# A change to a kernel

A Trainium2 kernel in raw Bass. Each change is traced through the code before it is run; then its result is given, and at the end why.

## The inputs

From the reference program:

~~~python
D_MODEL = 1024
BATCH = 1
SEQ = 512
DEPTH = 2
DEC_BATCH = 8
DEC_SEQ = 16
PAST_LEN = 512
CHUNK = 64
N_AB = (DEPTH + 1) // 2
N_ATT = DEPTH // 2
D_A = D_MODEL // 2
HEAD_A = 64
H_A = D_A // HEAD_A
DECAY_LORA = 64
AAA_LORA = 64
GATE_LORA = 128
A_COLS = 3 * D_A + DECAY_LORA + AAA_LORA + GATE_LORA
LNX_EPS = 64e-5
D_B = D_MODEL - D_A
GROUP_CH = 16
N_GROUPS = D_B // GROUP_CH
P_STATE = 64
AB_COLS = A_COLS + D_B
HEAD_DIM = 64
N_HEADS = D_MODEL // HEAD_DIM
N_KV = 4
GQ = N_HEADS // N_KV
WINDOW = 128
WIN_CHUNKS = WINDOW // CHUNK
WIN_BUF = min(WINDOW, PAST_LEN)
QKV_COLS = (N_HEADS + 2 * N_KV) * HEAD_DIM
SCALE = HEAD_DIM ** -0.5
D_FF = 4 * D_MODEL
RMS_EPS = 1e-6
kernel_name = 'hybrid_rwkv7_s5_swa_stream_step'
~~~

The reference program's inputs, by name, type and shape:

~~~text
x_prompt: float32 [1, 512, 1024]
x_sample: float32 [8, 16, 1024]
state_rwkv: float32 [1, 8, 8, 64, 64]
state_shift: float32 [1, 8, 1792]
state_ssm_re: float32 [1, 8, 32, 64]
state_ssm_im: float32 [1, 8, 32, 64]
cache_k: float32 [1, 8, 128, 4, 64]
cache_v: float32 [1, 8, 128, 4, 64]
norm_mix: float32 [2, 1024]
norm_ffn: float32 [2, 1024]
ab_w_in: float32 [1, 1024, 2304]
ab_mu: float32 [1, 1792]
rwkv_w0: float32 [1, 512]
rwkv_w2: float32 [1, 64, 512]
rwkv_a0: float32 [1, 512]
rwkv_a2: float32 [1, 64, 512]
rwkv_g2: float32 [1, 128, 512]
rwkv_k_k: float32 [1, 512]
rwkv_k_a: float32 [1, 512]
rwkv_r_k: float32 [1, 8, 64]
rwkv_lnx_w: float32 [1, 512]
rwkv_lnx_b: float32 [1, 512]
s5_lam_re: float32 [1, 32, 64]
s5_lam_im: float32 [1, 32, 64]
s5_log_dt: float32 [1, 32]
s5_b_re: float32 [1, 32, 64, 16]
s5_b_im: float32 [1, 32, 64, 16]
s5_c_re: float32 [1, 32, 16, 64]
s5_c_im: float32 [1, 32, 16, 64]
s5_d: float32 [1, 512]
s5_w_glu: float32 [1, 512, 512]
ab_w_out: float32 [1, 1024, 1024]
att_w_qkv: float32 [1, 1024, 1536]
att_q_norm: float32 [1, 64]
att_k_norm: float32 [1, 64]
att_sinks: float32 [1, 16]
att_w_out: float32 [1, 1024, 1024]
ffn_w1: float32 [2, 1024, 4096]
ffn_w2: float32 [2, 4096, 1024]
~~~

## The kernel

This version passes the check below. Parts that the changes do not touch are left out, as marked.

~~~python
from contextlib import ExitStack
import concourse.bass as bass
from concourse import mybir
F32 = mybir.dt.float32
F32R = mybir.dt.float32r
ALU = mybir.AluOpType
ACT = mybir.ActivationFunctionType
AX = mybir.AxisListType
P = 128
D = 1024
KT = D // P
NP_TOK, NB, ST = 512, 8, 16
T = NP_TOK + NB * ST
HALF = T // 2
NPAIR = 4
A_TILES = 14
# ... lines 17 to 23 left out
SLOT = 2048
# ... lines 25 to 31 left out
N_IN, N_OUT, N_FF, N_QKV = 9, 4, 8, 6
SLOTS = N_IN + N_OUT + 4 * N_FF + N_QKV + N_OUT + 4 * N_FF
# ... lines 34 to 54 left out
def hybrid_step(nc, xT, w, prm, cst, shift, w2a2, g2, wglu, bc5, h05, s0, ckT, cv, cko, cvo,
                y, o_shift, o_srw, o_prw, o_s5p, o_s5s, o_kv, o_ck, o_cv):
    with ExitStack() as ctx:
# ... lines 58 to 61 left out
        WR = sb("WR", [P, 2, SLOT])
# ... lines 63 to 74 left out
        WH = sb("WH", [P, 2, SLOT], F32R)
        WL = sb("WL", [P, 2, SLOT], F32R)
# ... lines 77 to 82 left out
        with ExitStack() as c3:
# ... lines 84 to 120 left out
            WG = WR[:, 0].rearrange("p (k c) -> p k c", k=4)
# ... lines 122 to 124 left out
                return Z[:, 4 + p, 0:T]
            def KAPPA(p):
                return Z[:, 8 + p, 0:T]
        with ExitStack() as c7:
            sb("OUT_HI", [P, 6, T], F32, c7)
            EEA = sb("EEA", [P, 2, T], F32, c7)
            sb("OUT_LO", [P, 6, T], F32, c7)
            KSA = sb("KSA", [P, 2, NB, KEYS], F32, c7)
            Q = sb("Q", [P, 8, T], F32, c7)
            KR = sb("KR", [P, 2, T], F32, c7)
            VP = sb("VP", [P, 2, CH + T], F32, c7)
            KD = sb("KD", [P, 4, NP_TOK], F32, c7)
            sb("REST", [P, 2 * KT * T - 8 * T - 2 * T - 2 * (CH + T) - 4 * NP_TOK], F32, c7)
            KSB = sb("KSB", [P, 1, NB, KEYS], F32, c7)
            EEB = sb("EEB", [P, 2, T], F32, c7)
        XF = X[:, :, :].rearrange("p k t -> p (k t)")
        UC = XF[:, 0:2560].rearrange("p (a g c) -> p a g c", a=4, g=8)
        CLA = XF[:, 2560:3712].rearrange("p (i j t c) -> p i j t c", i=2, j=4, t=L5 + 1)
        TOE = XF[:, 3712:4736].rearrange("p (g c) -> p g c", g=8)
        GS5 = XF[:, 4736:4864]
        BBP = XF[:, 4864:5120].rearrange("p (i j c) -> p i j c", i=2, j=4)
        UD, YD = [nc.dram_tensor(n, (4, P, T), F32, kind="Internal").ap() for n in ("u_rows", "y_rows")]
        GD = nc.dram_tensor("g_rows", (4, P, P), F32, kind="Internal").ap()
        VS = XF[:, 1024:3072].rearrange("p (n c) -> p n c", n=NB)
        VW = XF[:, 3072:5120].rearrange("p (n c) -> p n c", n=NCH)
        PT = VP[:, :, :].rearrange("p i t -> p (i t)")[:, 0:1024].rearrange("p (g q) -> p g q", g=8)
        XD = nc.dram_tensor("x_spill", (P, KT, T), F32, kind="Internal").ap()
        sc_flat = SC[:, 2:4].rearrange("p a t -> p (a t)")
        RQ = sc_flat[:, 1024:1104].rearrange("p (k c) -> p k c", k=4)
        SM = sc_flat[:, 1104:1200].rearrange("p (u a g) -> p u a g", u=2, a=6)
        SPL = CS[:, C_PS * P:C_PS * P + 256]
        QS = sc_flat[:, 0:1024].rearrange("p (k b c) -> p k b c", k=4, b=NB)
        QSV = sc_flat[:, 0:1024].rearrange("p (k b a t) -> p k b a t", k=4, b=NB, a=2)
        def CL(j5):
            return CLB if j5 % 2 else CLA
        def KS(kv):
            return KSA[:, kv % 2] if kv < 3 else KSB[:, 0]
        def ee(i):
            return (EEA if i < N_EARLY else EEB)[:, i % 2]
        def o_tiles(i, x):
            kv, t = i // KV_UNITS, i % KV_UNITS
            return PS[:, 7, 0:256].rearrange("p (a q) -> p a q", a=2), x[:, 2 * kv:2 * kv + 2, t * P:(t + 1) * P]
        def LO(p):
            return Z[:, 4 + p, 0:T]
        def LC(p):
            return Z[:, 8 + p, 0:T]
        LS, ARS = O0, [AR2, AR1]
        def prm_col(name, i=0):
            return PR[:, PRM[name][0] + i:PRM[name][0] + i + 1]
        def prm_cols(name):
            return PR[:, PRM[name][0]:PRM[name][0] + PRM[name][1]]
        def cstt(i):
            return CS[:, i * P:(i + 1) * P]
        IDN, ONES, BD = cstt(C_ID), cstt(C_ONE), cstt(C_BD)
        I64 = CS[:, C_I64:C_I64 + 64]
        RST = CS[:, C_RST:C_RST + T]
        RSTD = CS[:, C_RST:C_RST + T]
        ROWM = CS[:, C_ROW:C_ROW + 4]
        MASK16 = CS[:, C_M16:C_M16 + 16]
        def half_mask(at):
            return CS[:, at:at + 64]
        def prompt_cols(ap2d):
            return ap2d[:, 0:NP_TOK].rearrange("p (c t) -> p t c", t=L5)
        def sample_cols(ap2d, h):
            return ap2d[:, NP_TOK:T].rearrange("p (b h t) -> p h t b", h=2, t=L5)[:, h]
        def sem(name):
            return ctx.enter_context(nc.semaphore(name))
        params_in, cst_in, rst_in = sem("params_in"), sem("cst_in"), sem("rst_in")
        x_in = [sem(f"x_in{k}") for k in range(KT)]
        w_in = [sem("w_in0"), sem("w_in1")]
        w_split = sem("w_split")
        wh_in = [sem("wh_in0"), sem("wh_in1")]
        unit_done = sem("unit_done")
        unit_evac = sem("unit_evac")
        sq_added = sem("sq_added")
        sq_ready, norm_sum, rms_ready = sem("sq_ready"), sem("norm_sum"), sem("rms_ready")
        xn_hi, xn_lo = sem("xn_hi"), sem("xn_lo")
        h_hi, h_lo = sem("h_hi"), sem("h_lo")
        dve_seq, act_seq = sem("dve_seq"), sem("act_seq")
        u_relayout = [sem(f"u_relayout{a}") for a in range(4)]
        ud_out = [sem(f"ud_out{a}") for a in range(4)]
        glu_w_in, s5_in = sem("glu_w_in"), sem("s5_in")
        yd_out, y_relayout = sem("yd_out"), [sem(f"y_relayout{a}") for a in range(4)]
        s5_arg, s5_fn = sem("s5_arg"), sem("s5_fn")
        m1t_ready, m1_transposed, m1_ready = sem("m1t_ready"), sem("m1_transposed"), sem("m1_ready")
        bb_ready, bbp_ready, cl_ready = sem("bb_ready"), sem("bbp_ready"), sem("cl_ready")
        g5_done, gs5_evac, gd_out, toe_in = sem("g5_done"), sem("gs5_evac"), sem("gd_out"), sem("toe_in")
        xs_done, xs_evac, hs_ready = sem("xs_done"), sem("xs_evac"), sem("hs_ready")
        y5_done, g_sq, g_arg, g_tanh, g_out = sem("y5_done"), sem("g_sq"), sem("g_arg"), sem("g_tanh"), sem("g_out")
        glu_done, glu_tanh, glu_out = sem("glu_done"), sem("glu_tanh"), sem("glu_out")
        z_edge, zl_ready, lora_w_in, s0_in = sem("z_edge"), sem("zl_ready"), sem("lora_w_in"), sem("s0_in")
        srw_stored, prw_stored = sem("srw_stored"), sem("prw_stored")
        ln_inv, ln_spread, ln_scaled = sem("ln_inv"), sem("ln_spread"), sem("ln_scaled")
        rwkv_zeros, bonus_in = sem("rwkv_zeros"), sem("bonus_in")
        mixed, lora_act, wa_done, wa_act = sem("mixed"), sem("lora_act"), sem("wa_done"), sem("wa_act")
        kk_sq, kk_sum, kk_norm = sem("kk_sq"), sem("kk_sum"), sem("kk_norm")
        kk_inv, kk_spread, b_ready, bk_ready = sem("kk_inv"), sem("kk_spread"), sem("b_ready"), sem("bk_ready")
        pool_seq, g2_in = sem("pool_seq"), sem("g2_in")
        cs_ready, decay_exp, feat_ready = sem("cs_ready"), sem("decay_exp"), sem("feat_ready")
        bonus_sum, bonus_ready = sem("bonus_sum"), sem("bonus_ready")
        tr_done, tok_ready, gram_done, gm_ready = sem("tr_done"), sem("tok_ready"), sem("gram_done"), sem("gm_ready")
        lv_done, u0_done, u0_ready = sem("lv_done"), sem("u0_done"), sem("u0_ready")
        lx_done, xm_ready, lt_done = sem("lx_done"), sem("xm_ready"), sem("lt_done")
        tt_first, tt_ready = sem("tt_first"), sem("tt_ready")
        au_done, au_ready, ro_done, rt_ready, o0_ready = (sem("au_done"), sem("au_ready"), sem("ro_done"),
                                                          sem("rt_ready"), sem("o0_ready"))
        um_ready, gh_done, gh_ready = sem("um_ready"), sem("gh_done"), sem("gh_ready")
        gs_done, gs_ready, se_done, se_ready = sem("gs_done"), sem("gs_ready"), sem("se_done"), sem("se_ready")
        st_done, st_ready = sem("st_done"), sem("st_ready")
        oo_done, o_ready, ln_sum, oc_ready, ln_sq, ln_sd, ab_out = (sem("oo_done"), sem("o_ready"), sem("ln_sum"),
                                                                   sem("oc_ready"), sem("ln_sq"), sem("ln_sd"),
                                                                   sem("ab_out"))
        qk_inv, qk_spread = sem("qk_inv"), sem("qk_spread")
        qk_sq, qk_sum, qk_rms, qk_ready = sem("qk_sq"), sem("qk_sum"), sem("qk_rms"), sem("qk_ready")
        v_pad, kd_ready, cache_in, vw_tr, vw_ready = (sem("v_pad"), sem("kd_ready"), sem("cache_in"), sem("vw_tr"),
                                                      sem("vw_ready"))
        qs_ready, ks_ready, ks_in = sem("qs_ready"), sem("ks_ready"), sem("ks_in")
        x_spilled = sem("x_spilled")
        sc_done, sm_sub, sm_exp, sm_p = sem("sc_done"), sem("sm_sub"), sem("sm_exp"), sem("sm_p")
        pt_tr, pt_ready, pv_done, o_hi, o_lo = sem("pt_tr"), sem("pt_ready"), sem("pv_done"), sem("o_hi"), sem("o_lo")
        stored = sem("stored")
        AO = N_IN + N_OUT + 4 * N_FF + N_QKV
        block = ctx.enter_context(nc.Block())
        def sequencer(eng, s):
            n = [0]
            def o(ins):
                n[0] += 1
                ins.then_inc(s, 1)
                eng.wait_ge(s, n[0])
            return o
        stages, at = {}, 0
        for name, n in (("in", N_IN), ("out", N_OUT), ("up00", N_FF), ("dn00", N_FF), ("up01", N_FF), ("dn01", N_FF),
                        ("qkv", N_QKV), ("ao", N_OUT), ("up10", N_FF), ("dn10", N_FF), ("up11", N_FF), ("dn11", N_FF)):
            stages[name] = (at, n)
            at += n
        assert at == SLOTS
        def unit0(name):
            return 2 * stages[name][0]
        def end_unit(name):
            return 2 * sum(stages[name])
        NORM_UNIT = {1: lambda k: unit0("out") + k + 1, 2: lambda k: unit0("dn01") + 2 * k + 2,
                     3: lambda k: unit0("ao") + k + 1}
        NORM_AT = {0: 0, 1: 2, 2: 3, 3: 4}
        GROUPS = [(0, 1), (2, 3), (4,)]
        BANK = [0, 2, 4]
        LEVELS = [5, 5, 3]
        LV_PAIR = sum(LEVELS)
        TOK_ORDER, TOK_BANK = [4, 0, 1, 2, 3], [4, 5, 4, 5, 4]
        NST = NCH - 1
        def place(t):
            return (t // 2, t % 2, 2) if t < 4 else (2, 0, 1)
        def gm_at(t, hh, a):
            g, i, n = place(t)
            return 1024 * g + 256 * (hh * n + i) + 64 * a
        def tt_at(t, a, hh):
            g, i, n = place(t)
            return 512 * g + 256 * i + 128 * a + 64 * hh
        def xm_at(t, hh):
            g, i, n = place(t)
            return 256 * g + 128 * i + 64 * hh
        def group_tokens(ap2d, g):
            t0, n = GROUPS[g][0], len(GROUPS[g])
            return ap2d[:, t0 * P:(t0 + n) * P].rearrange("p (i c k) -> p i c k", c=2, k=64)
        def group_banks(g, at):
            n = len(GROUPS[g])
            return PS[:, BANK[g]:BANK[g] + 2, at:at + 64 * n].rearrange("p c (i k) -> p i c k", k=64)
        def wa_bank(p, low):
            return 2 * low if p == 0 else 6
        def kk_bank(p):
            return 5 if p == 0 else 7
        def kk_back_bank(p):
            return 0 if p == 0 else 6
        def bonus_bank(p):
            return 2 if p == 0 else 6
        def ln_bank(p):
            return 4 if p == NPAIR - 1 else 6
        def active(l):
            return [g for g in range(3) if LEVELS[g] > l]
        def lvn(p, l, g):
            return p * LV_PAIR + sum(len(active(m)) for m in range(l)) + active(l).index(g)
        @block.sync
        def _(sp):
            for k in range(KT):
                if k == 1:
                    sp.dma_start(PR[:, :], prm).then_inc(params_in, 16)
                    sp.dma_start(WR[:, 0], w[0]).then_inc(w_in[0], 16)
                sp.dma_start(X[:, k], xT[:, k]).then_inc(x_in[k], 16)
            sp.dma_start(CS[:, 0:C_RST], cst[:, 0:C_RST]).then_inc(cst_in, 16)
            sp.dma_start(WR[:, 1], w[1]).then_inc(w_in[1], 16)
            def load(i):
                for r in range(2):
                    sp.wait_ge(w_split, 4 * i + (2 * r - 2))
                    sp.dma_start(WR[:, r], w[bass.ds(2 * i + r, 1)].rearrange("a p c -> p (a c)")).then_inc(w_in[r], 16)
            def load_in(n):
                sp.wait_ge(w_split, 2 * n - 2)
                sp.dma_start(WR[:, n % 2], w[n]).then_inc(w_in[n % 2], 16)
            def toeplitz(j5):
                sp.wait_ge(gs5_evac, j5 + 1)
                sp.dma_start(GD[j5], GS5).then_inc(gd_out, 16)
                sp.wait_ge(gd_out, 16 * (j5 + 1))
                if j5 > 0:
                    sp.wait_ge(y5_done, j5)
                rows = GD[j5].rearrange("(g c) x -> c g x", c=16)
                for n in range(L5):
                    sp.dma_start(TOE[16 * (7 - n):16 * (8 - n), :, 16 * n:P], rows[:, :, 0:P - 16 * n]).then_inc(toe_in, 16)
            load_in(2)
            load_in(3)
            load_in(4)
            load_in(5)
            toeplitz(0)
            load_in(6)
            load_in(7)
            toeplitz(1)
            toeplitz(2)
            load_in(8)
            toeplitz(3)
            load_in(9)
            sp.wait_ge(w_split, 2 * N_IN)
            sp.dma_start(WG, wglu).then_inc(glu_w_in, 16)
            for a in range(4):
                sp.wait_ge(g_out, a + 1)
                sp.dma_start(YD[a], UC[:, a].rearrange("p g c -> p (g c)")).then_inc(yd_out, 16)
                sp.wait_ge(yd_out, 16 * (a + 1))
            for a in range(4):
                rows = YD[a].rearrange("(t c) (g n) -> g c t n", c=16, g=8)
                for g in range(8):
                    sp.dma_start(UF[16 * g:16 * g + 16, a], rows[g]).then_inc(y_relayout[a], 16)
            for k in range(KT):
                sp.dma_start(X[:, k], xT[:, k]).then_inc(x_in[k], 16)
            sp.wait_ge(glu_done, 4)
            sp.dma_start(WR[:, 0], w[N_IN + 1]).then_inc(w_in[0], 16)
            sp.wait_ge(w_split, 2 * N_IN + 2)
            sp.dma_start(WR[:, 1], w[N_IN + 2]).then_inc(w_in[1], 16)
            with sp.Fori((N_IN + 3) // 2, SLOTS // 2) as i:
                load(i)
            if SLOTS % 2:
                sp.wait_ge(w_split, 2 * (SLOTS - 2))
                sp.dma_start(WR[:, 0], w[SLOTS - 1]).then_inc(w_in[0], 16)
        @block.gpsimd
        def _(pool):
            def wslot(i):
                return w[i] if isinstance(i, int) else w[bass.ds(i, 1)].rearrange("a p c -> p (a c)")
            def split(r, k, reused):
                if reused:
                    pool.wait_ge(unit_done, 4 * k + (2 * r - 2))
                pool.dma_start(WH[:, r], wslot(2 * k + r)).then_inc(wh_in[r], 16)
                pool.wait_ge(w_in[r], 16 * k + 16)
                pool.wait_ge(wh_in[r], 16 * k + 16)
                nc.gpsimd.tensor_tensor(WL[:, r], WR[:, r], WH[:, r].bitcast(F32), ALU.subtract).then_inc(w_split, 2)
            o = sequencer(pool, pool_seq)
            gt, M, A, S_ = nc.gpsimd.tensor_tensor, ALU.mult, ALU.add, ALU.subtract
            def mix(tile, dst):
                zp = Z[:, tile, 1 + NP_TOK:ZW].rearrange("p (b t) -> p b t", b=NB)
                ds_ = dst[:, NP_TOK:T].rearrange("p (b t) -> p b t", b=NB)
                gt(dst[:, 0:NP_TOK], Z[:, tile, 0:NP_TOK], Z[:, tile, 1:1 + NP_TOK], S_)
                o(gt(ds_, zp[:, :, 0:ST], zp[:, :, 1:1 + ST], S_))
                o(gt(dst, dst, prm_col("mu", tile).broadcast_to((P, T)), M))
                gt(dst[:, 0:NP_TOK], dst[:, 0:NP_TOK], Z[:, tile, 1:1 + NP_TOK], A)
                return gt(ds_, ds_, zp[:, :, 1:1 + ST], A)
            def beta_kappa(p):
                pool.wait_ge(b_ready, p + 1)
                pool.wait_ge(decay_exp, p + 1)
                gt(BETA, TP[:, 3], TP[:, 1], M).then_inc(bk_ready, 1)
                gt(KAPPA(p), RKV[:, 1], TP[:, 1], M).then_inc(bk_ready, 1)
            def masked(a, src):
                four = (P, 4, 2, 64)
                return gt(TM3[:, a].rearrange("p b (h k) -> p b h k", h=2), src.unsqueeze(1).broadcast_to(four),
                          ROWM.unsqueeze(2).unsqueeze(3).broadcast_to(four), M).then_inc(um_ready, 1)
            def rwkv():
                pool.wait_ge(mixed, 2)
                mix(0, RKV[:, 0])
                mix(8, RKV[:, 2]).then_inc(mixed, 1)
                pool.wait_ge(y5_done, 4)
                pool.wait_ge(stored, 16 * 5)
                pool.wait_ge(mixed, 3)
                nc.gpsimd.memset(SG[:, 0], 0.0).then_inc(rwkv_zeros, 1)
                beta_kappa(0)
                for p in range(NPAIR):
                    pool.wait_ge(tr_done, 5 * p + 5)
                    if p + 1 < NPAIR:
                        pool.wait_ge(bonus_ready, p + 1)
                        mix(4 + p + 1, RKV[:, 1]).then_inc(mixed, 1)
                        mix(p + 1, RKV[:, 0])
                        mix(8 + p + 1, RKV[:, 2]).then_inc(mixed, 1)
                    pool.wait_ge(tok_ready, 5 * p + 1)
                    masked(0, TOK[:, 4, 0].rearrange("p (h k) -> p h k", h=2))
                    masked(2, TOK[:, 4, 2].rearrange("p (h k) -> p h k", h=2))
                    pool.wait_ge(au_ready, 3 * p + 1)
                    masked(1, AU[:, 4, :, 1])
                    if p + 1 < NPAIR:
                        beta_kappa(p + 1)
# ... lines 416 to 425 stand in the diff
            split(1, N_IN // 2, True)
            with pool.Fori(N_IN // 2 + 1, SLOTS // 2) as i:
                for r in range(2):
                    split(r, i, True)
            if SLOTS % 2:
                split(0, SLOTS // 2, True)
        @block.tensor
        def _(pe):
            mm, tr = nc.tensor.matmul, nc.tensor.transpose
            def norm(L):
                if L == 0:
                    pe.wait_ge(cst_in, 16)
                pe.wait_ge(sq_added, (KT - 1) * (L + 1))
                for h in range(2):
                    last = mm(PS[:, 4 + h, 0:HALF], ONES, SC[:, 3, h * HALF:(h + 1) * HALF], start=True, stop=True)
                last.then_inc(norm_sum, 1)
            def xn_wait(n):
                def wait(k):
                    pe.wait_ge(xn_hi, n * KT + k + 1)
                    pe.wait_ge(xn_lo, n * KT + k + 1)
                return wait
            def slot_as_ready(name, xh, xl, kt, wait, order, L=None):
                s0 = stages[name][0]
                pe.wait_ge(w_split, 2 * s0 + 2)
                wh = WH[:, s0 % 2].rearrange("p (k c) -> p k c", k=kt)
                wl = WL[:, s0 % 2].rearrange("p (k c) -> p k c", k=kt)
                if s0 > 0:
                    pe.wait_ge(unit_evac, 2 * s0)
                for n, k in enumerate(order):
                    wait(n)
                    for j in range(2):
                        for h in (range(2) if kt == KT else [j]):
                            out = PS[:, 2 * j + (h if kt == KT else 0), 0:HALF]
                            cols = slice(h * HALF, (h + 1) * HALF)
                            wc = slice(j * P, (j + 1) * P) if kt == KT else slice(0, P)
                            mm(out, wh[:, k, wc], xh[:, k, cols], start=(n == 0), stop=False)
                            mm(out, wh[:, k, wc], xl[:, k, cols], start=False, stop=False)
                            last = mm(out, wl[:, k, wc], xh[:, k, cols], start=False, stop=(n == kt - 1))
                        if n == kt - 1:
                            last.then_inc(unit_done, 1)
                    if L is not None and n == (KT - 1 if L == 0 else 2):
                        norm(L)
            def slot(name, i, u, xh, xl, kt, first=None, between=None):
                s0 = stages[name][0]
                par = (s0 + u) % 2
                pe.wait_ge(w_split, 2 * i + 2 * (s0 + 1))
                wh = WH[:, par].rearrange("p (k c) -> p k c", k=kt)
                wl = WL[:, par].rearrange("p (k c) -> p k c", k=kt)
                for j in range(2):
                    bank = first[j] if first else 2 * j
                    if name == "in" and i == 2:
                        pe.wait_ge(unit_evac, j + 1)
                    elif bank < 4:
                        pe.wait_ge(unit_evac, 2 * i + (2 * s0 + j - 1))
                    if bank == 4:
                        pe.wait_ge(rms_ready, 1)
                    for h in (range(2) if kt == KT else [j]):
                        out = PS[:, bank + (h if kt == KT else 0), 0:HALF]
                        cols = slice(h * HALF, (h + 1) * HALF)
                        wc = slice(j * P, (j + 1) * P) if kt == KT else slice(0, P)
                        for k in range(kt):
                            mm(out, wh[:, k, wc], xh[:, k, cols], start=(k == 0), stop=False)
                            mm(out, wh[:, k, wc], xl[:, k, cols], start=False, stop=False)
                            last = mm(out, wl[:, k, wc], xh[:, k, cols], start=False, stop=(k == kt - 1))
                            if h == 1 and k == kt - 1 and between:
                                last.then_inc(unit_done, 1)
                            if between:
                                between(48 * j + 24 * h + 3 * k + 3)
                    if not between:
                        last.then_inc(unit_done, 1)
            def stage(name, xh, xl, kt, wait=None, order=None, L=None):
                if wait:
                    slot_as_ready(name, xh, xl, kt, wait, order or range(kt), L)
                    slot(name, 1, 1, xh, xl, kt)
                with pe.Fori(1 if wait else 0, stages[name][1] // 2) as i:
                    for u in range(2):
                        slot(name, 2 * i + u, u, xh, xl, kt)
            def s5_transposes(j5):
                pe.wait_ge(m1t_ready, j5 + 1)
                if j5 > 0:
                    pe.wait_ge(gs5_evac, j5)
                    pe.wait_ge(xs_evac, 2 * j5)
                for ri in range(2):
                    for j in range(4):
                        last = tr(PS[:, 4 + ri, j * P:(j + 1) * P], M1T[:, ri, j], IDN)
                    last.then_inc(m1_transposed, 1)
            def s5_ends(j5):
                pe.wait_ge(u_relayout[j5], 16 * L5)
                pe.wait_ge(m1_ready, 2 * j5 + 2)
                for ri in range(2):
                    for j in range(4):
                        for g in range(2):
                            q = slice(64 * g, 64 * g + 64)
                            last = mm(PS[q, 4 + ri, j * NC5:(j + 1) * NC5], M1[:, ri, j, q], UC[:, j5, 4 * g + j],
                                      start=True, stop=True)
                    last.then_inc(xs_done, 1)
            def s5_kernel(j5):
                pe.wait_ge(cl_ready, j5 + 1)
                pe.wait_ge(bbp_ready, j5 + 1)
                pe.wait_ge(xs_evac, 2 * j5 + 1)
                for j in range(4):
                    for ri in range(2):
                        last = mm(PS[32 * j:32 * j + 32, 4, 0:P], BBP[:, ri, j],
                                  CL(j5)[:, ri, j, 0:L5].rearrange("p t c -> p (t c)"), start=(ri == 0), stop=(ri == 1))
                last.then_inc(g5_done, 1)
            def s5_y(j5):
                pe.wait_ge(toe_in, 16 * L5 * (j5 + 1))
                pe.wait_ge(hs_ready, j5 + 1)
                if j5 > 0:
                    pe.wait_ge(g_out, j5)
                for j in range(4):
                    for g in range(2):
                        q, out = slice(64 * g, 64 * g + 64), PS[:, 6 + g, j * NC5:(j + 1) * NC5]
                        mm(out, TOE[:, 2 * j + g], UC[:, j5, 4 * g + j], start=True, stop=False)
                        for ri in range(2):
                            last = mm(out, CL(j5)[q, ri, j, 1:1 + L5].rearrange("p t c -> p (t c)"), HS[q, ri, j],
# ... lines 542 to 986 left out
            def ao_part(j, ks):
                s0 = stages["ao"][0]
                wh = WH[:, s0 % 2].rearrange("p (k c) -> p k c", k=KT)
                wl = WL[:, s0 % 2].rearrange("p (k c) -> p k c", k=KT)
                wc = slice(j * P, (j + 1) * P)
                for k in ks:
# ... lines 993 to 998 left out
                    if k == KT - 1:
                        last.then_inc(unit_done, 1)
            def qkv_attention():
# ... lines 1002 to 1007 left out
                pe.wait_ge(w_split, 2 * AO + 2)
# ... lines 1009 to 1034 left out
                with pe.Fori(1, N_OUT // 2) as i:
# ... lines 1036 to 1049 left out
            for i in range(2, N_IN):
# ... lines 1051 to 1061 left out
        def _(act):
# ... lines 1063 to 1148 left out
            def in_stage():
# ... lines 1150 to 1177 left out
                act.wait_ge(unit_evac, 2 * N_IN)
# ... lines 1179 to 1233 left out
            def tiles(p):
# ... lines 1235 to 1247 left out
                act.dma_start(S0[:, :, :], s0[p]).then_inc(s0_in, 16)
# ... lines 1249 to 1293 left out
            def hidden(name, hidx):
                u0, b = unit0(name), FF_TILES * hidx
                if hidx % 2 == 1:
                    act.wait_ge(unit_done, u0)
                act.wait_ge(unit_evac, u0)
                with act.Fori(0, FF_TILES // 2) as i:
# ... lines 1300 to 1352 left out
            def qkv_attention():
# ... lines 1354 to 1369 left out
                for q in range(UNITS + 1):
# ... lines 1371 to 1385 left out
                    if q == 15:
                        act.wait_ge(unit_done, end_unit("qkv"))
# ... lines 1388 to 1417 left out
        def _(dve):
# ... lines 1419 to 1421 left out
            M, A, S_ = ALU.mult, ALU.add, ALU.subtract
# ... lines 1423 to 1426 left out
            def norm_low(L, n, k):
# ... lines 1428 to 1431 left out
                stt(xl[:, k], X[:, k], prm_col("g", 8 * L + k), xh[:, k].bitcast(F32), M, S_).then_inc(xn_lo, 1)
# ... lines 1433 to 1436 left out
            def evac_in(u):
                dve.wait_ge(unit_done, u + 1)
# ... lines 1439 to 1463 left out
            def cmul(outs, a, b, tmp):
# ... lines 1465 to 1468 left out
                for r_out, i_out, pick in outs:
                    tt(r_out, pick(tmp[0]), pick(tmp[1]), S_)
# ... lines 1471 to 1509 left out
            def s5_inputs():
# ... lines 1511 to 1522 left out
                o(tt(s[14], s[14], s[15], S_))
# ... lines 1524 to 1546 left out
            def s5_powers(j5):
# ... lines 1548 to 1559 left out
                tt(m1t[0], t[0], t[1], S_)
                tt(m1t[1], t[2], t[3], A).then_inc(m1t_ready, 1)
                dve.wait_ge(m1t_ready, j5 + 1)
            def s5_outs(j5):
# ... lines 1564 to 1575 left out
                tt(CL(j5)[:, 0].rearrange("p j t c -> p (j t c)"), TM[:, 0, 0:n], TM[:, 1, 0:n], S_)
                stt(CL(j5)[:, 1].rearrange("p j t c -> p (j t c)"), TM[:, 2, 0:n], -1.0, TM[:, 3, 0:n], M, S_).then_inc(cl_ready, 1)
                dve.wait_ge(cl_ready, j5 + 1)
            def s5_kernel(j5):
                dve.wait_ge(g5_done, j5 + 1)
                if j5 > 0:
                    dve.wait_ge(gd_out, 16 * j5)
                stt(GS5[:, 0:16], MASK16, prm_col("d5", j5), PS[:, 4, 0:16], M, A)
                v.tensor_copy(GS5[:, 16:P], PS[:, 4, 16:P]).then_inc(gs5_evac, 1)
            def s5_samples(j5):
                pr = slice(4 * j5, 4 * j5 + 4)
                two = (P, 2, 4, NB)
                p8 = [PW[:, ri, pr, L5:L5 + 1].unsqueeze(1).broadcast_to(two) for ri in range(2)]
                a, b = [TM[:, 2 * i:2 * i + 2, 512:512 + 4 * NB].rearrange("p i (j b) -> p i j b", j=4) for i in range(2)]
                v.tensor_copy(HS[:, :, :, NCP:NCP + NB], HB[:, :, 0, pr])
                for h in range(2):
                    tt(a, HB[:, :, h, pr], p8[0], M)
                    o(tt(b, HB[:, :, h, pr], p8[1], M))
                    tt(a[:, 0], a[:, 0], b[:, 1], S_)
                    o(tt(a[:, 1], a[:, 1], b[:, 0], A))
                    xs = XS[:, :, :, NCP + h * NB:NCP + (h + 1) * NB]
                    if h == 0:
                        tt(HS[:, :, :, NCP + NB:NCP + 2 * NB], a, xs, A)
                    o(tt(HB[:, :, h + 1, pr], a, xs, A))
            def s5_states(j5):
                pr = slice(4 * j5, 4 * j5 + 4)
                both = (P, 2, 4, NCP)
                dve.wait_ge(xs_evac, 2 * j5 + 2)
                e = [ET[:, ri, pr].unsqueeze(1).broadcast_to(both) for ri in range(2)]
                a, b = [TM[:, 2 * i:2 * i + 2, 0:4 * NCP].rearrange("p i (j c) -> p i j c", j=4) for i in range(2)]
                x = XS[:, :, :, 0:NCP]
                tt(a, x, e[0], M)
                o(tt(b, x, e[1], M))
                tt(a[:, 0], a[:, 0], b[:, 1], A)
                o(tt(a[:, 1], a[:, 1], b[:, 0], S_))
                rho = RHO[:, :, :].rearrange("p j c -> p (j c)")
                for i in range(2):
                    last = v.tensor_tensor_scan(TM[:, 2 + i, 0:4 * NCP], rho, TM[:, i, 0:4 * NCP], 0.0, M, A)
                o(last)
                tt(a, b, e[0], M)
                o(tt(HS4, b, e[1], M))
                if j5 > 0:
                    dve.wait_ge(y5_done, j5)
                for ri, op in ((0, S_), (1, A)):
                    tt(HS[:, ri, :, 1:NCP], a[:, ri, :, 0:NCP - 1], HS4[:, 1 - ri, :, 0:NCP - 1], op)
                    tt(HE[:, ri, pr], a[:, ri, :, NCP - 1], HS4[:, 1 - ri, :, NCP - 1], op)
                s5_samples(j5)
                v.engine_nop().then_inc(hs_ready, 1)
            def mix(tile, dst):
                zp = Z[:, tile, 1 + NP_TOK:ZW].rearrange("p (b t) -> p b t", b=NB)
                ds_ = dst[:, NP_TOK:T].rearrange("p (b t) -> p b t", b=NB)
                tt(dst[:, 0:NP_TOK], Z[:, tile, 0:NP_TOK], Z[:, tile, 1:1 + NP_TOK], S_)
                o(tt(ds_, zp[:, :, 0:ST], zp[:, :, 1:1 + ST], S_))
                stt(dst[:, 0:NP_TOK], dst[:, 0:NP_TOK], prm_col("mu", tile), Z[:, tile, 1:1 + NP_TOK], M, A)
                return stt(ds_, ds_, prm_col("mu", tile), zp[:, :, 1:1 + ST], M, A)
            def mix_first():
                dve.wait_ge(unit_evac, 2 * N_IN)
                v.tensor_copy(ZL[:, :, 0:1], Z[:, :, NP_TOK:NP_TOK + 1])
                o(v.tensor_copy(ZL[:, :, 1:1 + NB], Z[:, :, 1 + NP_TOK:ZW].rearrange("p a (b t) -> p a b t", b=NB)[:, :, :, ST]))
                v.engine_nop().then_inc(zl_ready, 1)
                mix(12, TL[:, 0])
                mix(13, TL[:, 1]).then_inc(mixed, 1)
                mix(4, RKV[:, 1]).then_inc(mixed, 1)
            def gelu_arg(j5):
                dve.wait_ge(g_sq, j5 + 1)
                gq = GQ.rearrange("p i j c -> p i (j c)")
                stt(gq, gq, 1.0, PS[:, 6:8, 0:4 * NC5], A, M).then_inc(g_arg, 1)
            def gelu_out(j5):
# ... lines 1644 to 1649 stand in the diff
                v.memset(TOE[:, :, :], 0.0)
                o(v.memset(BBP[:, :, :, :], 0.0))
                next(tables)
                rstd(0)
                next(tables)
                next(tables)
                evac_in(0)
# ... lines 1657 to 1662 stand in the diff
                next(turns)
# ... lines 1664 to 1675 stand in the diff
                dve.wait_ge(ud_out[1], 16)
                o(v.memset(HS[:, :, :, 0:1], 0.0))
# ... lines 1678 to 1683 stand in the diff
                s5_powers(2)
                gelu_arg(0)
# ... lines 1686 to 1701 stand in the diff
                gelu_arg(2)
                s5_kernel(3)
                gelu_out(2)
                evac_in(15)
                s5_states(3)
                gelu_arg(3)
                evac_in(16)
                gelu_out(3)
                evac_in(17)
                mix_first()
            def glu(j):
                dve.wait_ge(glu_tanh, j + 1)
                stt(GO[j], GO[j], 1.0, UF[:, j].rearrange("p t c -> p (t c)"), A, M).then_inc(glu_out, 1)
            def decay_sums(p):
                T1, T2, T3 = [TP[:, a] for a in range(3)]
                dve.wait_ge(wa_act, 2 * p + 1)
                if p > 0:
                    dve.wait_ge(bk_ready, 2 * p)
                else:
                    dve.wait_ge(rst_in, 16)
                o(ts(T1, T3, 1.0, -0.5 * EXPM05, A, M))
                o(v.tensor_tensor_scan(T2, RST, T1, 0.0, M, A))
                tt(T1, T2, T1, S_).then_inc(cs_ready, 1)
            def rates(p):
                K, T4 = RKV[:, 1], TP[:, 3]
                dve.wait_ge(wa_act, 2 * p + 2)
                dve.wait_ge(mixed, 2 * p + 3)
                o(ts(T4, T4, 0.5, 0.5, M, A))
                ts(KAPPA(p), K, prm_col("k_k", p), None, M)
                o(ts(BETA, T4, -1.0, prm_col("k_a", p), A, M))
                o(stt(K, BETA, 1.0, K, A, M))
            def bonus_terms(p):
                stt(BO[p % 2], RKV[:, 0], prm_col("r_k", p), RKV[:, 1], M, M).then_inc(bonus_in, 1)
            def kk_inverse(p):
                dve.wait_ge(kk_norm, p + 1)
                o(ts(KN[:, 0:10], KN[:, 0:10], 1e-12, None, ALU.max))
                o(v.reciprocal(KN[:, 0:10], KN[:, 0:10]))
                v.tensor_copy(TP[:, 4].rearrange("p (a c) -> p a c", c=64),
                              KN[:, 0:10].unsqueeze(2).broadcast_to((P, 10, 64))).then_inc(kk_inv, 1)
            def kk_scale(p):
                T4, T5, bank = TP[:, 3], TP[:, 4], kk_back_bank(p)
                dve.wait_ge(kk_spread, p + 1)
                o(tt(T5, PS[:, bank:bank + 2, :].rearrange("p a c -> p (a c)")[:, 0:T], KAPPA(p), M))
                tt(T4, T5, T4, M).then_inc(b_ready, 1)
            def reads_in(p):
                T1, T3, T5 = TP[:, 0], TP[:, 2], TP[:, 4]
                if p == 0:
                    dve.wait_ge(rwkv_zeros, 1)
                dve.wait_ge(decay_exp, p + 1)
                five = lambda ap: ap.rearrange("p (a t) -> p a t", a=5)
                stt(ARS[p % 2][:, :, 0], five(T5), -1.0, five(T1), M, M)
                o(tt(ARS[p % 2][:, :, 1], five(RKV[:, 0]), five(T3), M))
                v.tensor_copy(PEND[:, p % 2, 0:NCH], T3[:, CH - 1:NP_TOK:CH])
                v.tensor_copy(PEND[:, p % 2, NCH:NCH + NB], T3[:, NP_TOK + ST - 1:T:ST]).then_inc(feat_ready, 1)
            def bonus(p):
                dve.wait_ge(bonus_sum, p + 1)
                tt(h2(BO[p % 2]), halves(bonus_bank(p)), h2(RKV[:, 2]), M).then_inc(bonus_ready, 1)
            def finish_1(p):
                dve.wait_ge(oo_done, p + 1)
                dve.wait_ge(o0_ready, p + 1)
                tt(h2(LO(p)), halves(6), h2(O0), A).then_inc(o_ready, 1)
            def finish_2(p):
                dve.wait_ge(ln_sum, 3 * p + 1)
                stt(h2(LC(p)), halves(ln_bank(p)), -1.0 / 64, h2(LO(p)), M, A).then_inc(oc_ready, 1)
            def finish_3(p):
                dve.wait_ge(ln_sd, p + 1)
                o(v.reciprocal(KN[:, 10:20], KN[:, 10:20]))
# ... lines 1769 to 1945 left out
            def ab_low(k):
                dve.wait_ge(xn_hi, KT + AB_ORDER.index(k) + 1)
                if k < 4:
                    tt(XLB[:, k], Z[:, k, 0:T], XHB[:, k].bitcast(F32), S_).then_inc(xn_lo, 1)
                else:
                    hi = XHB[:, k].bitcast(F32)
                    stt(prompt_cols(XLB[:, k]), GO5[k - 4][:, :, 0:NCP], 0.25, prompt_cols(hi), M, S_)
                    for h in range(2):
                        last = stt(sample_cols(XLB[:, k], h), GO5[k - 4][:, :, NCP + h * NB:NCP + (h + 1) * NB], 0.25,
                                   sample_cols(hi, h), M, S_)
                    last.then_inc(xn_lo, 1)
            def add_tiles(name, L):
                dve.wait_ge(unit_evac, unit0(name))
                for k in range(KT):
                    u = unit0(name) + k
                    dve.wait_ge(unit_done, u + 1)
# ... lines 1962 to 1968 left out
            def add_halves_norm(name, L):
                u0 = unit0(name)
                dve.wait_ge(unit_evac, u0)
                for k in range(KT):
                    for j in range(2):
                        dve.wait_ge(unit_done, u0 + 2 * k + j + 1)
# ... lines 1975 to 1977 left out
            def add_halves(name):
                u0 = unit0(name)
                dve.wait_ge(unit_evac, u0)
                with dve.Fori(0, KT) as i:
                    for j in range(2):
                        dve.wait_ge(unit_done, 2 * i + (u0 + j + 1))
                        xk = X[:, bass.ds(i, 1), j * HALF:(j + 1) * HALF].rearrange("p a t -> p (a t)")
                        tt(xk, PS[:, 2 * j, 0:HALF], xk, A).then_inc(unit_evac, 1)
            def hidden(name, hidx):
                u0, b = unit0(name), FF_TILES * hidx
                with dve.Fori(0, FF_TILES // 2) as i:
                    for j in range(2):
                        dve.wait_ge(unit_done, 2 * i + (u0 + j + 1))
# ... lines 1991 to 1993 left out
                        tt(HL[:, m].rearrange("p a t -> p (a t)"), SC[:, 2 + j],
                           HH[:, m].rearrange("p a t -> p (a t)").bitcast(F32), S_).then_inc(h_lo, 1)
# ... lines 1996 to 2010 left out
            def qkv_evac(j):
                u0, tile = unit0("qkv"), QKV_TILES[j]
                dve.wait_ge(unit_done, u0 + j + 1)
# ... lines 2014 to 2023 left out
            def new_keys(kv):
                if kv == 2:
                    dve.wait_ge(sc_done, KV_UNITS)
                if kv == 3:
                    dve.wait_ge(unit_done, end_unit("qkv"))
# ... lines 2029 to 2045 left out
            def less_max(i):
# ... lines 2047 to 2059 left out
                tt(sm[2], sm[1], sink, S_).then_inc(sm_sub, 1)
# ... lines 2061 to 2066 left out
            def out_low(i):
# ... lines 2068 to 2070 left out
                tt(dst, ps, hi.bitcast(F32), S_).then_inc(o_lo, 1)
            def qkv_attention():
                dve.wait_ge(unit_done, unit0("qkv"))
# ... lines 2074 to 2156 left out
def kernel(**inputs):
# ... lines 2158 to 2172 left out
    w_in = up(np.concatenate([w_ab[:, :A_TILES * P], w_ab[:, A_TILES * P + order]], axis=1))[[6, 7, 8, 0, 2, 4, 1, 3, 5]]
    slots = [w_in, up(x["ab_w_out"][0][np.concatenate([np.arange(512), 512 + order])])]
# ... lines 2175 to 2199 left out
    s0 = x["state_rwkv"][0].reshape(NB, NPAIR, 2, 64, 64).transpose(1, 2, 4, 0, 3)
# ... lines 2201 to 2204 left out
    arrays = dict(
# ... lines 2206 to 2208 left out
        s0=s0.reshape(NPAIR, P, NB, 64), ckT=ckT, cv=cv[:, 64:].reshape(NB, 64, 256).transpose(1, 0, 2),
# ... lines 2210 to 2232 left out
~~~

## The check

Each version is built for the chip and then run in the instruction-level simulator with its race detector on. The run must end, and the outputs must be finite and agree with the reference within bounds. A version can fail by a data race, a semaphore race, a deadlock, NaN or inf, wrong values, a read of memory that it has not written, or a refusal by the build. The simulator fills memory that was never written with NaN and refuses most reads of bytes that still belong to an earlier tile.

## Change 1, to the kernel above

~~~diff
--- before.py
+++ after.py
@@ -416,10 +416,9 @@
             split(0, 0, False)
             split(1, 0, False)
             pool.wait_ge(cst_in, 16)
-            with pool.Fori(1, N_IN // 2) as i:
-                for r in range(2):
-                    split(r, i, True)
-            split(0, N_IN // 2, True)
+            for n in range(2, N_IN):
+                pool.wait_ge(unit_done, 2 * n - 2)
+                pool.dma_start(WH[:, n % 2], w[n]).then_inc(wh_in[n % 2], 16)
             rwkv()
             pool.wait_ge(gh_done, 2 * NPAIR)
             pool.wait_ge(ro_done, NPAIR)
@@ -1644,6 +1643,11 @@
                 dve.wait_ge(g_tanh, j5 + 1)
                 stt(UC[:, j5].rearrange("p (i j) c -> p i (j c)", i=2), GT.rearrange("p i j c -> p i (j c)"), 1.0,
                     PS[:, 6:8, 0:4 * NC5], A, M).then_inc(g_out, 1)
+            def low_part(n):
+                r, k = n % 2, n // 2
+                dve.wait_ge(w_in[r], 16 * k + 16)
+                dve.wait_ge(wh_in[r], 16 * k + 16)
+                tt(WL[:, r], WR[:, r], WH[:, r].bitcast(F32), S_).then_inc(w_split, 2)
             def in_stage(steps):
                 tables, inputs, turns = steps, s5_inputs(), s5_turns()
                 dve.wait_ge(xn_lo, KT)
@@ -1657,6 +1661,7 @@
                 next(turns)
                 next(tables)
                 evac_in(1)
+                low_part(2)
                 evac_in(2)
                 next(inputs)
                 next(inputs)
@@ -1664,12 +1669,14 @@
                 next(turns)
                 next(turns)
                 evac_in(3)
+                low_part(3)
                 evac_in(4)
                 s5_outs(0)
                 s5_powers(0)
                 evac_in(5)
                 next(turns)
                 next(turns)
+                low_part(4)
                 evac_in(6)
                 s5_powers(1)
                 next(turns)
@@ -1678,6 +1685,7 @@
                 o(v.memset(RHO[:, :, 0:1], 0.0))
                 evac_in(7)
                 s5_kernel(0)
+                low_part(5)
                 evac_in(8)
                 s5_states(0)
                 s5_outs(1)
@@ -1686,16 +1694,19 @@
                 evac_in(9)
                 gelu_out(0)
                 s5_kernel(1)
+                low_part(6)
                 evac_in(10)
                 s5_states(1)
                 evac_in(11)
                 s5_powers(3)
+                low_part(7)
                 evac_in(12)
                 s5_outs(2)
                 gelu_arg(1)
                 s5_kernel(2)
                 evac_in(13)
                 s5_states(2)
+                low_part(8)
                 evac_in(14)
                 gelu_out(1)
                 s5_outs(3)
~~~

### Trace

1. The diff, hunk by hunk.
   - Pool: the `Fori(1, N_IN // 2)` of `split` and `split(0, N_IN // 2, True)` go. For n = 2..8, Pool now only waits `unit_done >= 2n-2` and loads `WH[:, n % 2]`, incrementing `wh_in[n % 2]`.
   - DVE: a new `low_part(n)` waits on `w_in[r]` and `wh_in[r]`, writes `WL[:, r]` and increments `w_split` by 2.
   - DVE order: `low_part(2)` comes after `evac_in(1)`, 3 after 3, 4 after 5, 5 after 7 and `s5_kernel(0)`, 6 after 9, 7 after 11, 8 after 13.
   - `w_split` therefore has Pool as producer for slots 0 and 1, DVE for slots 2 to 8, and Pool again from slot 9.

2. Operands. `tt(WL[:, r], WR[:, r], WH[:, r].bitcast(F32), S_)` takes two SBUF inputs and an SBUF output, all [128, 2048] starting at partition 0. This is the subtraction that Pool did. VectorE reads and writes SBUF, and both inputs start in one quadrant, so the operands are legal.

3. DMA counts. For n = 2, r = 0, k = 1 the waits ask 32: slot 0 gave 16 and slot 2 gives 16. For n = 5, r = 1, k = 2 they ask 48, from slots 1, 3 and 5. For n = 8, k = 4 they ask 80, from slots 0, 2, 4, 6 and 8. Slot 9 in `split(1, 4, True)` asks 80 of `wh_in[1]`, from slots 1, 3, 5, 7 and 9. All counts agree.

4. Can `low_part(n)` overwrite WL while PE still reads slot n-2? It has no `unit_done` wait of its own. However, `wh_in` for slot n comes from a DMA issued after `pool.wait_ge(unit_done, 2 * n - 2)`. For n = 4 that is 6, so units 0 to 5 (slots 0 to 2) are done. The chain through the DMA orders the write after PE's reads.

5. Can the Pool load of `WH[:, n % 2]` overtake the DVE read of slot n-2? For n = 6, `unit_done >= 10` means slot 4 is finished. PE began slot 4 only at `w_split >= 10`, which counts DVE's `low_part(4)`. This is ordered once DVE is the only producer still adding.

6. Deadlock. `low_part(n)` needs `unit_done >= 2n-2`, and the `evac_in(2n-3)` before it already asks exactly that: `evac_in(7)` asks 8 for n = 5, `evac_in(13)` asks 14 for n = 8.
   - The WR loads: `load_in(6)` stands behind `toeplitz(0)`, which needs `gs5_evac >= 1`; `s5_kernel(0)` precedes `low_part(5)`. It also needs `w_split >= 10`, met after `low_part(4)`.
   - `load_in(8)` stands behind `toeplitz(2)`, which needs `gs5_evac >= 3` and `y5_done >= 2`. DVE passes `s5_kernel(2)` before `low_part(8)`, and `gelu_arg(1)` waits on `g_sq`, which follows the second y output in the pipeline; the ACT lines for it are left out.
   - No cycle appears in the printed lines.

7. Handoff back to Pool at slot 9. `rwkv()` starts with `pool.wait_ge(mixed, 2)`, and DVE gives that in `mix_first`, after `low_part(8)` in its queue. Pool's increment for slot 9 therefore comes after all of DVE's. `load_in(9)` asks `w_split >= 16`, slots 0 to 7, correct for reuse of `WR[:, 1]`.

8. Handoff from Pool to DVE at slot 2. What orders Pool's increment for slot 1 before DVE's increment for slot 2? Walk back from `low_part(2)`:
   - `evac_in(1)` waits `unit_done >= 2`, so slot 0 is done. Slot 0 in `slot_as_ready` waits only `w_split >= 2*0 + 2 = 2`, Pool's first subtraction.
   - `w_in[0] >= 32` comes from `load_in(2)`, which waits `w_split >= 2`. Again only slot 0.
   - `wh_in[0] >= 32` comes from the Pool DMA for n = 2, issued after `cst_in` and `unit_done >= 2`. The slot 1 subtraction precedes it on Pool, but Pool does not wait for its completion.
   - `evac_in(2)`, the first that needs slot 1, stands after `low_part(2)`.

9. Does Pool's program order close this? The Trainium skill, on the GPSIMD engine, states that completion gates only what waits on an instruction's semaphore and does not hold back the next Pool instruction. So the DMA may be issued with the slot 1 subtraction still unfinished, and its landing in `wh_in[0]` does not show that subtraction complete. Pool's code itself uses `sequencer` waits where completion matters, and none stands here.

10. The effect, with numbers. After slot 0, `w_split` = 2. If DVE's slot 2 increment lands first, it becomes 4 with `WL[:, 1]` unfinished.
    - PE at slot 1 waits `2*1 + 2*(0+1) = 4`, so it may start on unfinished `WL[:, 1]`.
    - SP in `load_in(3)` waits `2*3 - 2 = 4`, so it may overwrite `WR[:, 1]` while Pool still reads it.
    Both waits are meant for Pool's second increment and can be met by DVE's. In the former code all these increments came from one engine in order, so 4 could only mean slots 0 and 1.

11. Could an omitted line order it? The DVE steps between `evac_in(0)` and `low_part(2)` include one `next(turns)` and one `next(tables)` whose bodies are left out, as are PE's lines around the "in" stage. The printed waits show no dependence on slot 1. By timing, Pool's subtraction probably finishes long before slot 0's 96 matmuls, so the values would probably be right; ordering is still not established.

12. Weighing. Slots, counts, reuse of WL and WH, and progress hold for n from 4 on. The fault is the shared `w_split` at the change of producer: the waits for 4 can be met by different increments from Pool and DVE. The memory hazards on `WL[:, 1]` and `WR[:, 1]` are its consequences, so the forecast is a semaphore race reported first.

Verdict before the run: it fails with a semaphore race (chance of passing: 27 in 100).

### Result

The version failed with a semaphore race.

~~~text
SemaphoreRace: DVE (I-10790) increments semaphore 113:w_split from 4 to 6 and is not ordered after SP (I-67)'s wait for it >= 4, which can be met by Pool (I-223) (incremented it to 4) and also by this update: on hardware the wait may pass after either.
~~~

## Trying a fix

Step 8 found it: Pool's I-223 is the slot 1 increment to 4, SP's I-67 is likely `load_in(3)`, and DVE's I-10790 is likely `low_part(2)`. DVE must wait for Pool's 4 before adding; at slot 9, `mixed` already orders the return.

~~~diff
--- before.py
+++ after.py
@@ -1645,4 +1645,5 @@
                     PS[:, 6:8, 0:4 * NC5], A, M).then_inc(g_out, 1)
             def low_part(n):
+                dve.wait_ge(w_split, 2 * n)
                 r, k = n % 2, n // 2
                 dve.wait_ge(w_in[r], 16 * k + 16)
~~~

At n = 2 the new wait asks 4, so DVE adds only after both Pool increments, which are the ones SP's and PE's waits for 4 count. Slot 1's subtraction needs nothing from DVE, so no cycle opens. From n = 3 the wait asks only for earlier increments, already queued on DVE. The remaining risk is a second fault in left-out PE or ACT lines, which seems modest. Chance of passing: 86 in 100.

The patched version passed the check.

The run confirms the forecast in the simulator; no chip run was made. The wait at n = 2 cures the fault; for n = 3 to 8 the increments already come in order from DVE's queue, and the wait adds at most that the earlier subtraction has completed. Against "DVE must wait": a separate semaphore for DVE's increments is another way. Given up is starting slot 2's subtraction before slot 1's ends; `evac_in(2)`, next in DVE's queue, needed slot 1 anyway.

## Why change 1 failed

The message reports an increment that could also meet a wait and is not ordered after that wait. Such an increment is safe when it is ordered after the wait, or after the increments that the wait counted; DVE's first one was ordered after neither. Before the change Pool alone raised `w_split`, slot by slot, which gave that order.

On a chip, the Trainium skill's GPSIMD page says that completion does not hold back the next Pool instruction. Whether timing ever lets DVE win is not run.

The trace in hindsight. The verdict was right, reached in steps 8 to 10. The message confirms the SP wait; the PE wait for 4 at slot 1, named beside it in step 10, is not in the message and its call is left out, though the same arithmetic applies. Step 11 rested on unprinted bodies of `next(turns)` and `next(tables)`; the result shows that they do not order the increment after the SP wait. Step 6's `g_sq` claim also rested on left-out ACT lines; the patched version, with the same DVE order and one more wait in `low_part`, ran to its end in the simulator. The memory hazards on `WL[:, 1]` and `WR[:, 1]` have no run of their own; the added wait removes the early wake-up behind both.

To carry over. When part of a counted stream of work moves to another engine but keeps its semaphore, check at each change of producer that the new producer's first increment is ordered, for every wait that it could also help to meet, after that wait or after the increments which that wait counts.
